# A change to a kernel

A Trainium2 kernel in raw Bass. Each change is traced through the code before it is run; then its result is given, and at the end why.

## The inputs

From the reference program:

~~~python
D_MODEL = 1024
BATCH = 1
SEQ = 256
DEPTH = 2
GRID_W = 64
CTX_LEN = 256
N_MIXERS = 3
D_FF = 2816
N_MOD = 9
EPS = 1e-6
SSD_D_INNER = 2 * D_MODEL
SSD_HEAD_DIM = 64
SSD_N_HEADS = SSD_D_INNER // SSD_HEAD_DIM
SSD_N_GROUPS = 4
SSD_D_STATE = 128
SSD_CONV_W = 5
SSD_CHUNK = 128
SSD_GN = SSD_N_GROUPS * SSD_D_STATE
SSD_CONV_DIM = SSD_D_INNER + 2 * SSD_GN
SSD_IN_DIM = SSD_D_INNER + SSD_CONV_DIM + 2 * SSD_N_HEADS
POOL_WINDOWS = (2, 4, 8, 16)
POOL_GROUPS = 4
POOL_GROUP_DIM = D_MODEL // POOL_GROUPS
HY_ORDER = 2
HY_SHORT_W = 3
HY_EMB_DIM = 33
HY_BANDS = (HY_EMB_DIM - 1) // 2
HY_FILTER_HIDDEN = 64
HY_MAX_DECAY = math.log(1e-2) / 0.3
HY_MIN_DECAY = math.log(1e-2) / 1.5
MIX_WIDTH = 2 * D_MODEL
HEAD_DIM = 128
HGRN_WIDTH = MIX_WIDTH // 2
NSA_WIDTH = MIX_WIDTH - HGRN_WIDTH
HGRN_HEADS = HGRN_WIDTH // HEAD_DIM
NSA_HEADS = NSA_WIDTH // HEAD_DIM
NSA_KV_GROUPS = 2
NSA_HEADS_PER_GROUP = NSA_HEADS // NSA_KV_GROUPS
KV_WIDTH = NSA_KV_GROUPS * HEAD_DIM
def setup_inputs(seed=0):
    out = dict(first_inputs(seed))
    for name, value in second_inputs(seed + 1).items():
        if name != "x":
            out[name + "_2"] = value
    return out
def setup_inputs(seed=0):
    import zlib
    import numpy as np
    out = dict(_drawn_inputs(seed))
    spreads = {}
    factors = {'pool_b': 3.416, 'cmp_pos_k_2': 8.0, 'cmp_b1_k_2': 64.0, 'cmp_b1_v_2': 8.0}
    for name, (base, spread) in spreads.items():
        noise = np.random.default_rng([zlib.crc32(name.encode()), seed]).standard_normal(out[name].shape)
        drawn = base * np.exp(spread * noise) if base else spread * noise
        out[name] = __import__('jax').numpy.asarray(drawn.astype(out[name].dtype))
    for name, factor in factors.items():
        out[name] = (out[name] * factor).astype(out[name].dtype)
    return out
~~~

## The kernel

This version passes the check below. Parts that the changes do not touch are left out, as marked.

~~~python
from contextlib import ExitStack
import numpy as np
import concourse.bass as bass
from concourse import mybir
F32 = mybir.dt.float32
F32R = mybir.dt.float32r
U8 = mybir.dt.uint8
ALU = mybir.AluOpType
ACT = mybir.ActivationFunctionType
AX = mybir.AxisListType
P = 128
T = 256
TT = T // P
D = 1024
KB = D // P
# ... lines 16 to 19 left out
EPS = 1e-6
# ... lines 21 to 36 left out
CMP_BLOCK, CMP_STRIDE = 32, 16
NCMP = (T - CMP_BLOCK) // CMP_STRIDE + 1
ROT = 32
# ... lines 40 to 43 left out
ADA_CHUNKS = N_MOD * D // 256
# ... lines 45 to 51 left out
G = {}
_n = 0
for _name, _count in STREAM:
    G[_name] = _n
# ... lines 56 to 58 left out
NORMS = ["ctx_f0", "lat_f0", "ctx_ssd", "lat_ssd", "lat_f1", "l1_f0", "l1_pool", "l1_f1",
         "pre0", "post0", "pre1", "post1"]
N = {name: i for i, name in enumerate(NORMS)}
SPLIT_NORMS = [n for n in NORMS if n not in ("post0", "post1")]
NSP = {name: i for i, name in enumerate(SPLIT_NORMS)}
BY_TOKEN = {"lat_ssd": 3, "lat_f1": 3, "l1_f0": 3, "l1_pool": 3, "l1_f1": 4, "pre0": 2, "post0": 3,
# ... lines 65 to 68 left out
X_STAGES = ["load", "ffn0", "ffn1", "ssd_out", "ffn2", "ffn3", "pool", "ffn4", "final", "out0", "out1"]
XD = {name: 8 * (i + 1) for i, name in enumerate(X_STAGES)}
# ... lines 71 to 87 left out
def shape_constants():
    ident = np.eye(P, dtype=np.float32)
# ... lines 90 to 131 left out
def two_block_kernel(nc, a, out):
    ctx = ExitStack()
    with ctx:
        base = 16512
        KIB = 1024
# ... lines 137 to 149 left out
        u_hi, u_lo = u_hl[:, 0, :, :], u_hl[:, 1, :, :]
        scratch_at = top[0]
        scratch = fixed("scratch", [P, KB, T])
# ... lines 153 to 160 left out
        zero_col = fixed("zero_col", [P, 1])
        root_table = fixed("root_table", [P, 1])
        fold_cols = fixed("fold_cols", [P, KB, 2])
        fold_g = fixed("fold_g", [P, KB])
# ... lines 165 to 171 left out
        def over(name, shape, off, dt=F32):
            assert off + int(np.prod(shape[1:])) * (1 if dt == U8 else 4) <= room, (name, off, room)
            return nc.alloc_sbuf_tensor_at(name, shape, dt, offset=region + off)
# ... lines 175 to 181 left out
        both = streams[:, :, 0:2 * KB * T].rearrange("p s (h k t) -> p s h k t", h=2, k=KB)
# ... lines 183 to 191 left out
        rstd = [over(f"rstd{i}", [P, T], (62 + i) * KIB) for i in range(2)]
# ... lines 193 to 228 left out
        hq = over("hgrn_q", [P, H2, T], 0)
        hb = over("hgrn_b", [P, H2, T], 8 * KIB)
        hk = over("hgrn_k", [P, H2, T], 16 * KIB)
# ... lines 232 to 256 left out
        pt0 = over("pt_keys0", [P, H2, T], 72 * KIB)
        pt1 = over("pt_keys1", [P, H2, P], 80 * KIB)
# ... lines 259 to 264 stand in the diff
        keep_f, keep_b = consts[:, P:2 * P], consts[:, P + T:2 * P + T]
        causal = consts[:, P + 2 * T:2 * P + 2 * T]
# ... lines 267 to 273 left out
        def col(name):
            tile, at, n = ROWS[name]
            return cols[:, tile * P + at:tile * P + at + n]
        bank = [ctx.enter_context(nc.psum_tensor(f"bank{i}", [P, 512], F32)) for i in range(8)]
# ... lines 278 to 285 left out
        lo_done = [ctx.enter_context(nc.semaphore(f"lo_done{i}")) for i in range(SLOTS)]
        ada_in = [ctx.enter_context(nc.semaphore(f"ada_in{i}")) for i in range(ADA_FIRST)]
# ... lines 288 to 294 stand in the diff
             "conv_in", "conv_done", "conv_silu", "turned", "lat_kept", "ctx_kept", "state_done", "state_kept",
             "skip_done", "off_done", "off_added", "cb_done", "cb_kept", "cb_masked", "z_kept", "seg_done", "e_done", "m_done",
             "diag_done", "y_added", "gated", "g_root", "g_norm", "g_turned", "g_hi_kept", "g_ready")
        make("pool_first", "pool_kept", "pool_done", "pool_cols")
        make("proj_kept", "lev_diff", "lev_exp", "lev_ready", "lev_done", "lev_kept", "off_kept", "attn_zero", "lb_diff", "lb_exp",
# ... lines 300 to 306 left out
        S = sem
# ... lines 308 to 315 left out
        FFNS = [("ffn0", 0, 0), ("ffn1", 0, 0), ("ffn2", 0, 1), ("ffn3", 1, 0), ("ffn4", 1, 1)]
# ... lines 317 to 319 left out
        PROJ = ([(1024 + 256 * i, 256, False) for i in range(4)] + [(256 * i, 256, False) for i in range(4)]
                + [(2048 + 256 * i, 256, True) for i in range(4)]
                + [(5120, 256, False), (5376, 256, False), (5632, 256, False), (6144, 256, False),
                   (5888, 256, True), (6400, 256, True)]
# ... lines 324 to 329 stand in the diff
        DIAG_AT, AV_AT = 9, 27
        ROPE_AT = [16, 17, 22, 23, 24, 25]
# ... lines 332 to 334 left out
        row_src = {"ada_b0": a["ada_b"].rearrange("l (r p) -> (l r) p", p=P)[0:P],
# ... lines 336 to 339 left out
                   "pre": a["pre_norm_2"].rearrange("l (k p) -> (l k) p", p=P),
# ... lines 341 to 352 left out
        def _(sp):
            def load(c, src, n, j=0):
# ... lines 355 to 357 left out
                dst = raw[slot][:, 0:n]
                if len(src.shape) == 3:
                    dst = dst.rearrange("p (k n) -> p k n", k=src.shape[1])
                sp.dma_start(dst, src).then_inc(landed[slot], 16)
# ... lines 362 to 424 left out
        def _(pool):
            def load_ada(q, slot, layer):
                src = kxn(a["ada_w"][layer])[:, :, bass.ds((q - layer * ADA_CHUNKS) * 256, 256)]
                pool.dma_start(ada[slot][:, :, :], src).then_inc(ada_in[slot], 16)
            def load_ada_half(pair, half, layer):
                src = kxn(a["ada_w"][layer])[:, 4 * half:4 * half + 4,
# ... lines 431 to 489 left out
            pool.wait_ge(S["x_done"], XD["ssd_out"])
# ... lines 491 to 496 left out
            for l in range(DEPTH):
                pool.wait_ge(S["x_done"], XD["final"] if l == 0 else XD["out0"])
                pool.memset(attn[:, :, :, :], 0.0).then_inc(S["attn_zero"], 1)
                pool.wait_ge(S["scan_done"], l + 1)
                for lev, half in enumerate(LEVELS):
# ... lines 502 to 506 left out
                    pool.tensor_tensor(bv[:, :, 1, :], hv_[:, :, 1, :], ref, ALU.subtract).then_inc(S["lev_diff"], 1)
                    pool.tensor_tensor(bv[:, :, 0, :], ref, hv_[:, :, 0, :], ALU.subtract).then_inc(S["lev_diff"], 1)
                pool.wait_ge(S["av_done"], 4 * (l + 1))
                for kv in range(2):
                    pool.memset(win[kv][:, :, :, NCMP:16], 0.0).then_inc(S["win_made"], 1)
                    for half in range(2):
                        n0 = CMP_STRIDE * half
                        pos = col("pos_v" if kv else "pos_k")[:, CMP_BLOCK * l + n0:CMP_BLOCK * l + n0 + CMP_STRIDE]
                        src = kvc[:, kv, :, :].rearrange("p g (n b) -> p b g n", b=CMP_STRIDE)[:, :, :, half:half + NCMP]
# ... lines 516 to 519 left out
        def _(pe):
# ... lines 521 to 524 left out
            def take(c, j=0):
                pe.wait_ge(lo_done[c % SLOTS], c // SLOTS + 1 + j)
            def norm(name, bk=3):
                n = N[name]
                for k in range(KB):
                    pe.wait_ge(S["squares"], KB * n + k + 1)
# ... lines 531 to 536 stand in the diff
                    pe.wait_ge(S["fold_cols"], 3)
                for k in range(KB):
                    pe.wait_ge(S["squares"], KB * n + k + 1)
                    for tile in range(TT):
                        dst = b[:, 2 * tile:2 * tile + 2] if fold else b[:, tile:tile + 1]
                        m = pe.matmul(dst, scratch[:, k, tile * P:(tile + 1) * P],
# ... lines 543 to 548 stand in the diff
                                  rstd[n % 2][:, tile:tile + 1].to_broadcast([P, P]), ident, start=True, stop=True)
                m.then_inc(S["rstd_spread"], 1)
            def ada_sums(slots, loads, bk, by_half):
                for slot in slots:
                    pe.wait_ge(ada_in[slot], 16 * loads)
                for k in range(KB):
                    for blk in range(4):
# ... lines 556 to 559 left out
                        m = pe.matmul(bank[bk][strip:strip + 32, 0:P], scv[:, k, :], w,
# ... lines 561 to 564 left out
            def ada_turn(pair, bk, at, buf):
                pe.wait_ge(S["ada_rows"], pair + 1)
                pe.transpose(bank[bk][:, at:at + P], ada_rows[buf][:, :], ident).then_inc(S["ada_turned"], 1)
            def ada_turn_one(pair):
                pe.wait_ge(S["ada_done"], pair + 1)
                for blk in range(4):
# ... lines 571 to 597 stand in the diff
                                k == 0, k == KB - 1)
                return m
            def project_tokens(c, bk, n, uh, ul):
                take(c)
                wh, wl = chunk(c, KB, n)
                for tile in range(TT):
                    t = slice(tile * P, (tile + 1) * P)
                    for k in range(KB):
                        m = mm3(bank[bk][:, tile * n:(tile + 1) * n], uh[:, k, t], ul[:, k, t], wh[:, k, :],
                                wl[:, k, :], k == 0, k == KB - 1)
                return m
            def ffn(i, beside=None):
                name, l, s = FFNS[i]
                g = G[name]
                uh, ul = (uc_hi, uc_lo) if i == 0 else (u_hi, u_lo)
                m0 = ADA_FIRST // 2 + (ADA_FFN // 2) * i
                pairs = FP * i
                def hidden(c, bk, u_from=None, j=0, between=None):
                    take(c, j)
                    if u_from is not None:
                        first_products(c, bk, uh, ul, u_from).then_inc(S["chunk_used"], 1)
# ... lines 619 to 627 left out
                    m.then_inc(S["chunk_used"], 1)
# ... lines 629 to 687 left out
            for t in range(ROW_TILES):
                n = P if t < ROW_TILES - 1 else LAST_ROWS
                dst = bank[t // 4][:, (t % 4) * P:(t % 4) * P + n]
# ... lines 691 to 935 left out
            def turn_probs(l, br, n):
# ... lines 937 to 941 left out
                for hh in range(4):
                    h = 4 * half + hh
                    src = (pr0[:, h, :], pr1[:, h, 0:P], pr1[:, h, P:T])[part]
# ... lines 945 to 957 left out
            def compress(l, i):
# ... lines 959 to 961 left out
                if i % 2 == 0:
                    pe.wait_ge(S["proj_kept"], NP_ * l + 29 + kv)
# ... lines 964 to 968 left out
                m.then_inc(S["chunk_used"], 1)
            def sum_parts(l, kv):
                pe.wait_ge(S["cmp_parts"], 2 * l + kv + 1)
                n = 0
                for r in range(2):
                    for s in range(2):
                        m = pe.matmul(bank[5 + kv][:, 256:288], cmp_parts[0:64, kv, r * P:(r + 1) * P],
                                      ident[0:64, 32 * s:32 * s + 32], start=n == 0, stop=n == 3)
                        n += 1
                m.then_inc(S["cmp_summed"], 1)
            def rope(l, r):
                src = ksw[0:ROT, r, :, :] if r < 2 else nq[0:ROT, 2 * (r - 2):2 * (r - 2) + 2, :]
                pe.wait_ge(S["proj_kept"], NP_ * l + (15, 16, 19, 20, 21, 22)[r])
                if r or l:
                    pe.wait_ge(S["rope_done"], 6 * l + r)
# ... lines 984 to 997 stand in the diff
                    if i >= 3:
# ... lines 999 to 1007 stand in the diff
                    if i == DIAG_AT:
                        level(l, -1)
# ... lines 1010 to 1106 left out
                for o in range(4):
                    for kh in range(2):
# ... lines 1109 to 1112 left out
                        if o == 3 and kh == 0:
                            pe.wait_ge(S["squares"], 8 * N[f"post{l}"] + 2)
                        out_chunk(G[f"out{l}"] + 2 * o + kh, o, kh, o % 3, fin_hi, fin_lo)
                norm_by_token(f"post{l}")
            pe.wait_ge(S["x_done"], XD["out1"])
# ... lines 1118 to 1124 left out
        def _(act):
            def hi(c, slot, loads, n=CH, first=False):
                act.wait_ge(landed[slot], 16 * loads)
                if not first:
                    act.wait_ge(S["chunk_used"], c - 2)
                nc.scalar.activation(whi[slot][:, 0:n], raw[slot][:, 0:n], ACT.Copy).then_inc(S["hi_done"], 1)
            def hi_at(c):
                if c < CHUNKS:
                    hi(c, c % SLOTS, c // SLOTS + 1, CHUNK_FLOATS.get(c, CH), c < SLOTS)
            def squares(name, src, ready):
                if name not in ("ctx_f0", "lat_f0", "ctx_ssd"):
                    nc.scalar.activation(root_table[:, :], zero_col[:, :], ACT.Sqrt)
# ... lines 1137 to 1142 stand in the diff
                n = N[name]
                act.wait_ge(S["stat_done"], n + 1)
# ... lines 1145 to 1152 stand in the diff
            def shifted(l, s, v):
                return lambda k: mods[l][:, 8 * 3 * s + k, v:v + 1]
            def ffn(i, beside=None):
                g = G[FFNS[i][0]]
# ... lines 1157 to 1159 left out
                def silu(j, c):
                    act.wait_ge(S["chunk_used"], c + 1)
                    nc.scalar.activation(hs[:, :], bank[0][:, :], ACT.Silu).then_inc(S["silu_done"], 1)
                def h_rounded(j, to=h_hi):
                    act.wait_ge(S["mult_done"], pairs + j)
                    nc.scalar.activation(to[:, :, :].rearrange("p k t -> p (k t)"), hf[:, :], ACT.Copy)\
# ... lines 1166 to 1189 left out
            nc.scalar.activation(scv[:, :, 0], col("c"), ACT.Silu).then_inc(S["silu_c"], 1)
            nc.scalar.activation(scv[:, :, 1], col("c_ctx"), ACT.Silu).then_inc(S["silu_c"], 1)
# ... lines 1192 to 1286 left out
            def group_roots(g0, g1):
                act.wait_ge(S["act_step"], 2 * g1)
                nc.scalar.activation(small[:, 24 + 2 * g0:24 + 2 * g1], small[:, 16 + 2 * g0:16 + 2 * g1], ACT.Sqrt,
                                     bias=EPS, scale=1.0 / 512).then_inc(S["g_root"], 1)
            def g_rounded(u):
                act.wait_ge(S["g_turned"], u + 1)
                for kk in range(2):
                    k = 2 * u + kk
                    nc.scalar.activation(g_hi[:, k, :], bank[G_BANKS[u % 4]][:, kk * T:(kk + 1) * T], ACT.Identity,
                                         scale=col("ssd_norm")[:, k:k + 1], bias=0.0).then_inc(S["g_hi_kept"], 1)
# ... lines 1297 to 1337 left out
            for l in range(DEPTH):
                for i, name in enumerate(("cmp_w2_k_2", "cmp_w2_v_2")):
                    act.dma_start(w2[:, l, i, :], a[name][l]).then_inc(S["w2_in"], 16)
            for g in range(len(WINDOWS)):
                if g < len(WINDOWS) - 1:
                    act.wait_ge(S["pool_first"], g + 1)
                else:
                    act.wait_ge(S["chunk_used"], G["pool"] + 1)
                nc.scalar.activation(pq[:, :, g, :], bank[4 + g][:, :].rearrange("p (t n) -> p t n", t=TT), ACT.Copy)\
                    .then_inc(S["pool_kept"], 1)
            squares("l1_f1", x, after("pool"))
            root("l1_f1")
            rounded("l1_f1", u_hi, shifted(1, 2, 0))
            ffn(4)
# ... lines 1352 to 1358 stand in the diff
                    nc.scalar.activation(r[:, 0:TT], r[:, 12:12 + TT], ACT.Sqrt).then_inc(S["root_done"], 1)
                    act.wait_ge(S["fold_sum"], 3)
                    nc.scalar.activation(r[:, 4:4 + TT], r[:, 16:16 + TT], ACT.Sqrt, bias=EPS, scale=1.0 / D)\
# ... lines 1362 to 1379 stand in the diff
                    if i == 4:
                        act.wait_ge(S["hgrn_step_v"], 3 * l + 1)
                        nc.scalar.activation(scratch[:, :, :], scratch[:, :, :], ACT.Exp).then_inc(S["hgrn_step_a"], 1)
                        act.wait_ge(S["hgrn_step_a"], 3 * l + 1)
                        nc.scalar.activation(qk[:, :, :], scratch[:, :, :], ACT.Ln, bias=1.0)\
                            .then_inc(S["hgrn_step_a"], 1)
                    if i == 5:
                        act.wait_ge(S["hgrn_step_v"], 3 * l + 3)
                        nc.scalar.activation(hk[:, :, :], hk[:, :, :], ACT.Exp).then_inc(S["hgrn_step_a"], 1)
                        if l:
                            nc.scalar.activation(qk[:, :, :], scratch[:, :, :], ACT.Exp).then_inc(S["hgrn_step_a"], 1)
                    if i == 6 and l:
                        act.wait_ge(S["hgrn_step_v"], 3 * l + 4)
                        nc.scalar.activation(scratch[:, :, :], qk[:, :, :], ACT.Ln).then_inc(S["hgrn_step_a"], 1)
# ... lines 1394 to 1398 left out
                    if i == LEVEL_AT(0):
                        act.wait_ge(S["lev_done"], (NL + 1) * l + 2)
                        for b in range(2):
                            nc.scalar.activation(attn_off[:, 4 * b:4 * b + 4, :].rearrange("p h t -> p (h t)"),
                                                 bank[b][:, :], ACT.Copy).then_inc(S["off_kept"], 1)
                    if i == AV_AT:
                        for b in range(4):
                            act.wait_ge(S["av_done"], 4 * l + b + 1)
                            nc.scalar.activation(o_h[:, 2 * b:2 * b + 2, :].rearrange("p h t -> p (h t)"),
                                                 bank[b][:, :], ACT.Copy).then_inc(S["o_kept"], 1)
                            nc.scalar.activation(scratch[:, 2 * b:2 * b + 2, :].rearrange("p h t -> p (h t)"),
                                                 bank[b][:, :], ACT.Square).then_inc(S["o_sq"], 1)
# ... lines 1411 to 1432 left out
                def keep_turned(br, n):
# ... lines 1434 to 1439 left out
                    into = (pt0[:, h0:h0 + 4, 0:P], pt0[:, h0:h0 + 4, P:T], pt1[:, h0:h0 + 4, :])[part]
# ... lines 1441 to 1446 left out
                def hidden_silu(kv):
# ... lines 1448 to 1450 left out
                    nc.scalar.activation(hid[:, :, :].rearrange("p g n -> p (g n)"),
                                         bank[5 + kv][:, 256:288], ACT.Silu,
                                         bias=col("b1_v" if kv else "b1_k")[:, l:l + 1]).then_inc(S["cmp_silu"], 1)
# ... lines 1454 to 1496 left out
                for o in range(4):
                    for kh in range(2):
                        i = 35 + 2 * o + kh
                        if kh:
                            act.wait_ge(S["chunk_used"], c0 + i + 1)
                            nc.scalar.activation(y_out[:, 2 * o:2 * o + 2, :].rearrange("p k t -> p (k t)"),
                                                 bank[o % 3][:, :], ACT.Copy).then_inc(S["out_kept"], 1)
                            for blk in range(2):
                                nc.scalar.activation(scratch[:, 2 * o + blk, :], bank[o % 3][:, blk * T:(blk + 1) * T],
                                                     ACT.Square).then_inc(S["squares"], 1)
# ... lines 1507 to 1509 left out
            for n in (0, 2):
                act.wait_ge(S["x_out_turned"], n + 1)
                nc.scalar.activation(x_out[:, n // 2, 0:512], bank[4 + n][:, :], ACT.Copy).then_inc(S["x_out_kept"], 1)
        @block.vector
        def _(ve):
            steps = [0]
            def step():
                steps[0] += 1
                return steps[0]
# ... lines 1519 to 1523 left out
            def lo_at(c):
                if c < CHUNKS:
                    lo(c, CHUNK_FLOATS.get(c, CH))
            def recip(name):
                n = N[name]
                ve.wait_ge(S["root_done"], n + 1)
                c = slice(0, TT if name in BY_TOKEN else T)
                ve.reciprocal(rstd[n % 2][:, c], rms[n % 2][:, c]).then_inc(S["recip_done"], 1)
            def spread(name):
                if name not in BY_TOKEN:
                    ve.wait_ge(S["recip_done"], N[name] + 1)
                    return rstd[N[name] % 2][:, :]
                ve.wait_ge(S["rstd_spread"], NBT[name] + 1)
                return bank[BY_TOKEN[name]][:, T:2 * T]
            def modulation(l, s, v):
                ve.wait_ge(S["mods_done"], ADA_CHUNKS * l + 4 * (3 * s + 2))
                at = 8 * (3 * s + 1)
                g0 = 8 * (3 * l + s)
# ... lines 1542 to 1554 stand in the diff
                                                dst_hi[:, b, :].bitcast(F32), ALU.add, ALU.subtract)\
# ... lines 1556 to 1561 stand in the diff
            def ada_keep(pair):
                ve.wait_ge(S["ada_turned"], pair + 1)
                ve.tensor_tensor(mods_all[:, bass.ds(4 * pair, 4), :],
                                 bank[3][:, 0:P].rearrange("p (b v) -> p b v", v=32)[:, :, 0:2],
                                 cols[:, bass.ds(4 * pair, 4)].unsqueeze(2).to_broadcast([P, 4, 2]), ALU.add)\
# ... lines 1567 to 1588 left out
            def ffn(i, beside=None):
                name, l, s = FFNS[i]
                g = G[name]
                dst, v = (xc, 1) if i == 0 else (x, 0)
                m0 = ADA_FIRST // 2 + (ADA_FFN // 2) * i
                pairs = FP * i
                def mult(j, used=None, hh=h_hi, hl=h_lo):
                    ve.wait_ge(S["silu_done"], pairs + j)
                    ve.wait_ge(S["chunk_used"], g + 3 * j - 1 if used is None else used)
# ... lines 1598 to 1634 left out
                lo_at(g + 3 * FP + 1)
                ve.wait_ge(S["mods_done"], ADA_CHUNKS * l + 4 * (6 * s + 3))
                at = 8 * (6 * s + 2)
                ve.tensor_scalar(gate[:, :], mods[l][:, at:at + 8, v], 0.5, None, ALU.mult).then_inc(S["dve_step"], 1)
                ve.wait_ge(S["dve_step"], step())
                for b in range(KB):
                    if b < 6:
                        ve.wait_ge(S["y_done"], 3 * i + b // 2 + 1)
                    else:
                        ve.wait_ge(S["chunk_used"], g + 3 * FP)
# ... lines 1645 to 1650 stand in the diff
            ve.tensor_copy(cols[:, 4 * P:4 * P + LAST_ROWS], bank[1][:, 0:LAST_ROWS]).then_inc(S["cols_done"], 1)
            for n in range(8):
                ve.wait_ge(S["x_turned"], n + 1)
                pr = n % 4
                ve.tensor_copy((xc, x)[n // 4][:, 2 * pr:2 * pr + 2, :].rearrange("p k t -> p (k t)"),
                               bank[4 + pr][:, :]).then_inc(S["x_done"], 1)
# ... lines 1657 to 1673 left out
            def masks():
                ve.wait_ge(S["mask_in"], 16)
                ve.tensor_copy(level_mask[:, :, :], mask_in[:, :, :]).then_inc(S["dve_step"], 1)
                step()
                ve.memset(fold_cols[:, :, 0], 1.0).then_inc(S["fold_cols"], 1)
                ve.tensor_tensor(fold_cols[:, :, 1], col("final_g"), col("final_g"), ALU.mult).then_inc(S["fold_cols"], 1)
                ve.tensor_tensor(fold_g[:, :], col("final_g"), col("pre")[:, 0:KB], ALU.mult).then_inc(S["fold_cols"], 1)
                ve.tensor_tensor(lbc[:, 0, :], lg[:, 0, :], lg[:, 1, :], ALU.max).then_inc(S["dve_step"], 1)
# ... lines 1682 to 1686 left out
                ve.tensor_tensor(lbc[:, 0, :], e2[:, 0, :], e2[:, 1, :], ALU.add).then_inc(S["dve_step"], 1)
# ... lines 1688 to 1693 left out
                ve.tensor_tensor(lbc[:, 0, :], e2[:, 0, :], e2[:, 1, :], ALU.add).then_inc(S["dve_step"], 1)
                ve.wait_ge(S["dve_step"], step())
                ve.tensor_tensor(e2[:, 1, :], lbc[:, 0, :], e2[:, 0, :], ALU.subtract).then_inc(S["dve_step"], 1)
                ve.wait_ge(S["dve_step"], step())
                ve.tensor_scalar(e2[:, 1, :], e2[:, 1, :], 0.0, None, ALU.max).then_inc(S["dve_step"], 1)
                ve.wait_ge(S["dve_step"], step())
                ve.tensor_scalar(lbc[:, 0, :], e2[:, 1, :], 2.0 ** -64, None, ALU.max).then_inc(S["dve_step"], 1)
                ve.tensor_scalar(lbc[:, 1, :], e2[:, 1, :], -1.0, 1.0, ALU.mult, ALU.add).then_inc(S["dve_step"], 1)
# ... lines 1702 to 1728 left out
            ve.tensor_scalar(t3, e_, 2.0, None, ALU.add).then_inc(S["dve_step"], 1)
# ... lines 1730 to 1732 left out
            ve.tensor_tensor(z_, e_, t3, ALU.mult).then_inc(S["dve_step"], 1)
            ve.wait_ge(S["dve_step"], step())
            ve.tensor_tensor(z2, z_, z_, ALU.mult).then_inc(S["dve_step"], 1)
            ve.wait_ge(S["dve_step"], step())
            ve.tensor_scalar(pl, z2, 1.0 / 15, None, ALU.mult).then_inc(S["dve_step"], 1)
            for odd in (13, 11, 9, 7, 5, 3):
                ve.wait_ge(S["dve_step"], step())
                ve.scalar_tensor_tensor(pl, pl, 1.0 / odd, z2, ALU.add, ALU.mult).then_inc(S["dve_step"], 1)
            ve.wait_ge(S["dve_step"], step())
            ve.scalar_tensor_tensor(pl, pl, 1.0, z_, ALU.add, ALU.mult).then_inc(S["dve_step"], 1)
            ve.tensor_scalar(t1, v_, 0.0, None, ALU.max).then_inc(S["dve_step"], 1)
# ... lines 1744 to 1746 left out
            ve.scalar_tensor_tensor(dt, pl, 2.0, t1, ALU.mult, ALU.add).then_inc(S["dve_step"], 1)
            ve.wait_ge(S["dve_step"], step())
            ve.tensor_scalar(t1, dt, acol[R, 2:3], -1.0, ALU.mult, ALU.mult).then_inc(S["dve_step"], 1)
# ... lines 1750 to 1756 left out
            ve.tensor_copy(q_rows[RF, :], sum_f[:, 0:T]).then_inc(S["dve_step"], 1)
            ve.memset(acol[RF, 3:4], 0.0).then_inc(S["dve_step"], 1)
            ve.tensor_copy(acol[RB, 3:4], sum_b[:, T - 1:T]).then_inc(S["dve_step"], 1)
# ... lines 1760 to 1771 left out
            def ctx_keep(i):
                xi = i - 4
                src = bank[2][:, :].rearrange("p (t n) -> p t n", t=TT)
# ... lines 1775 to 1792 left out
            def conv(i):
# ... lines 1794 to 1798 left out
                for w in range(CONV_W):
                    if w:
                        ve.wait_ge(S["dve_step"], steps[0])
                    for blk in range(2):
                        acc = cacc[:, blk, 0:ns, :]
                        src = cpad[i % 2][:, blk, 0:ns, w:w + T]
# ... lines 1805 to 1841 left out
                        ve.tensor_tensor(yg, yg, tmp_off[:, (n - 1) % 2, :], ALU.add).then_inc(S["dve_step"], 1)
# ... lines 1843 to 1955 left out
                ve.tensor_tensor(x[:, b, :], x[:, b, :], scratch[:, b, :], ALU.add).then_inc(S["x_done"], 1)
# ... lines 1957 to 1960 left out
            def folded_recip():
                n = N["pre0"]
                r, b = rms[n % 2], bank[BY_TOKEN["pre0"]][:, 0:2 * TT].rearrange("p (t s) -> p t s", s=2)
                ve.wait_ge(S["stat_done"], n + 1)
                ve.tensor_scalar(r[:, 8:8 + TT], b[:, :, 0], EPS / D, EPS * EPS, ALU.mult, ALU.add)\
                    .then_inc(S["fold_sum"], 1)
                ve.wait_ge(S["fold_sum"], 1)
                ve.scalar_tensor_tensor(r[:, 12:12 + TT], b[:, :, 1], 1.0 / D, r[:, 8:8 + TT], ALU.mult, ALU.add)\
                    .then_inc(S["fold_sum"], 1)
                ve.tensor_copy(r[:, 16:16 + TT], b[:, :, 0]).then_inc(S["fold_sum"], 1)
                recip("pre0")
                ve.wait_ge(S["final_root"], 1)
                ve.reciprocal(rstd[n % 2][:, 4:4 + TT], r[:, 4:4 + TT]).then_inc(S["final_recip"], 1)
            def final_x():
                ve.wait_ge(S["final_spread"], 1)
                for k in range(KB):
                    ve.scalar_tensor_tensor(x[:, k, :], bank[3][:, 0:T], col("final_g")[:, k:k + 1], x[:, k, :],
                                            ALU.mult, ALU.mult).then_inc(S["x_done"], 1)
            def softmax_scale(l, total, w, gate_):
                ve.tensor_scalar(w, total, 1e-30, None, ALU.max).then_inc(S["dve_step"], 1)
# ... lines 1981 to 1983 left out
                ve.wait_ge(S["proj_kept"], NP_ * l + 23)
                ve.tensor_tensor(w, w, gate_, ALU.mult).then_inc(S["dve_step"], 1)
# ... lines 1986 to 1988 left out
            def rope(t, sin, cos, ps, shape):
                tmp = rtmp[:, 0:shape[1], 0:shape[2]]
                ve.tensor_tensor(tmp, ps, sin.unsqueeze(1).to_broadcast(shape), ALU.mult).then_inc(S["dve_step"], 1)
                ve.tensor_tensor(t, t, cos.unsqueeze(1).to_broadcast(shape), ALU.mult).then_inc(S["dve_step"], 1)
# ... lines 1993 to 1995 left out
            def keep_level(l, i):
# ... lines 1997 to 2001 left out
                for b in range(4):
                    ve.copy_predicated(flat[:, 4 * b:4 * b + 4, :],
# ... lines 2004 to 2021 stand in the diff
                        if i == LEVEL_AT(lev) + 1:
                            keep_level(l, lev)
                    for lev in range(NL):
                        if i == LEVEL_AT(lev) - 1:
                            bv = halves((qk, scratch)[lev % 2], LEVELS[lev])
                            ve.wait_ge(S["lev_exp"], NL * l + lev + 1)
                            ve.wait_ge(S["proj_kept"], kept + 8)
                            ve.tensor_tensor(bv[:, :, 1, :], bv[:, :, 1, :], halves(hq, LEVELS[lev])[:, :, 1, :], ALU.mult)
                            ve.tensor_tensor(bv[:, :, 0, :], bv[:, :, 0, :], halves(hk, LEVELS[lev])[:, :, 0, :], ALU.mult)\
                                .then_inc(S["lev_ready"], 1)
                    if i == NP_ - 1:
                        ve.wait_ge(S["proj_kept"], kept + 27)
# ... lines 2034 to 2046 left out
                    if i == 4:
                        ve.wait_ge(S["proj_kept"], kept + 4)
                        ve.scalar_tensor_tensor(scratch[:, :, :], hk[:, :, :], -1.0, hk[:, :, :], ALU.mult, ALU.min)\
                            .then_inc(S["hgrn_step_v"], 1)
                    if i == 5:
                        ve.wait_ge(S["hgrn_step_a"], aa + 2)
                        ve.scalar_tensor_tensor(scratch[:, :, :], hk[:, :, :], 0.0, qk[:, :, :], ALU.min, ALU.subtract)\
                            .then_inc(S["hgrn_step_v"], 1)
                        ve.wait_ge(S["hgrn_step_v"], va + 2)
                        ve.tensor_tensor(hk[:, :, :], scratch[:, :, :], hk[:, :, :], ALU.subtract)\
                            .then_inc(S["hgrn_step_v"], 1)
                    if i == 6 and l:
                        ve.wait_ge(S["hgrn_step_a"], aa + 4)
# ... lines 2060 to 2107 left out
                def keep_turned(br, n):
# ... lines 2109 to 2114 left out
                    into = (pt0[:, h0:h0 + 4, 0:P], pt0[:, h0:h0 + 4, P:T], pt1[:, h0:h0 + 4, :])[part]
# ... lines 2116 to 2135 left out
                ve.tensor_reduce(c_max, sc, AX.X, ALU.max).then_inc(S["dve_step"], 1)
                ve.wait_ge(S["dve_step"], step())
                ve.tensor_scalar(c_max, c_max, -1e20, None, ALU.max).then_inc(S["dve_step"], 1)
# ... lines 2139 to 2143 left out
                ve.tensor_reduce(c_sum, pc, AX.X, ALU.add).then_inc(S["dve_step"], 1)
# ... lines 2145 to 2173 left out
                for hp in range(4):
                    hs2 = slice(2 * hp, 2 * hp + 2)
                    ve.wait_ge(S["fin_hi_done"], 8 * l + 4 + hp + 1)
                    ve.tensor_tensor(fin_lo[:, H2 + 2 * hp:H2 + 2 * hp + 2, :], scratch[:, hs2, :],
                                     fin_hi[:, H2 + 2 * hp:H2 + 2 * hp + 2, :].bitcast(F32), ALU.subtract)\
                        .then_inc(S["fin_done"], 1)
                for i in range(35, 42):
                    lo_at(c0 + i + 3)
                recip(f"post{l}")
                n = N[f"post{l}"]
                r = spread(f"post{l}")
                for k in range(KB + 1):
                    if k < KB:
                        ve.scalar_tensor_tensor(scratch[:, k, :], r, col("post")[:, 8 * l + k:8 * l + k + 1],
                                                y_out[:, k, :], ALU.mult, ALU.mult).then_inc(S["scaled"], 1)
                    if k:
# ... lines 2190 to 2195 stand in the diff
_INS = ("x", "c", "ctx", "c_ctx", "ada_w", "ada_b", "norm_g", "ffn_w_gate", "ffn_w_up", "ffn_w_down", "ssd_w_in",
        "ssd_conv_w", "ssd_conv_b", "ssd_a_log", "ssd_dt_bias", "ssd_d", "ssd_norm_g", "ssd_w_out", "pool_w", "pool_b",
        "pool_scale", "final_g", "pre_norm_2", "post_norm_2", "w_in_2", "hgrn_lb_logits_2", "hgrn_out_norm_2",
# ... lines 2199 to 2214 left out
~~~

## The check

Each version is built for the chip and then run in the instruction-level simulator with its race detector on. The run must end, and the outputs must be finite and agree with the reference within bounds. A version can fail by a data race, a semaphore race, a deadlock, NaN or inf, wrong values, a read of memory that it has not written, or a refusal by the build. The simulator fills memory that was never written with NaN and refuses most reads of bytes that still belong to an earlier tile.

## Change 1, to the kernel above

~~~diff
--- before.py
+++ after.py
@@ -259,6 +259,9 @@
         ptc = over("pt_cmp", [P, H2, T], 16 * KIB)
         prc = over("p_cmp", [P, TT, H2, 16], 84 * KIB)
         y_out = over("y_out", [P, KB, T], 72 * KIB)
+        ax_hl = over("ax_hl", [P, 2, KB, T], 32 * KIB, F32R)
+        ax_hi, ax_lo = ax_hl[:, 0, :, :], ax_hl[:, 1, :, :]
+        late_rstd = over("late_rstd", [P, T], 71 * KIB)
         x_out = over("x_out", [P, TT, D], 24 * KIB)
         ident = consts[:, 0:P]
         rtmp = consts[0:ROT, P:P + 2 * T].rearrange("p (g t) -> p g t", t=T)
@@ -288,7 +291,7 @@
         make("hi_done", "chunk_used",
              "ada_half", "ada_done", "ada_rows", "ada_acc", "ada_turned", "mods_done", "silu_c",
              "cols_turned", "cols_done", "x_turned", "x_done",
-             "squares", "stat_done", "root_done", "fold_cols", "fold_sum", "final_root", "final_recip", "final_spread", "recip_done", "rstd_spread", "scaled", "u_hi_done", "u_done",
+             "squares", "stat_done", "root_done", "fold_cols", "fold_sum", "final_root", "final_recip", "final_spread", "recip_done", "rstd_spread", "ax_hi_done", "ax_done", "scaled", "u_hi_done", "u_done",
              "silu_done", "mult_done", "h_hi_done", "h_done", "y_done",
              "dve_step", "act_step")
         make("dt_taken", "dt_exp", "dt_cols", "tok_turned", "tok_done", "q_stored",
@@ -324,6 +327,7 @@
                 + [(4096 + 256 * i, 256, False) for i in range(4)] + [(6656, 24, True)]
                 + [(3072 + 256 * i, 256, False) for i in range(4)] + [(6680 + 256 * i, 256, False) for i in range(4)])
         NP_ = len(PROJ)
+        LATE = 4
         TURNS = [(0, 0), (0, 1), (1, 0), (2, 0), (1, 1), (2, 1)]
         NL = len(LEVELS)
         LEVEL_AT = lambda i: 11 + 2 * i
@@ -531,6 +535,9 @@
                     m = pe.matmul(bank[bk][:, 0:T], ones[:, :], scratch[:, k, :], start=k == 0, stop=k == KB - 1)
                 m.then_inc(S["stat_done"], 1)
             def norm_by_token(name):
+                token_stat(name)
+                token_spread(name)
+            def token_stat(name):
                 n, b = N[name], bank[BY_TOKEN[name]]
                 fold = name == "pre0"
                 if fold:
@@ -543,6 +550,8 @@
                                       fold_cols[:, k, :] if fold else ones[:, 0:1],
                                       start=k == 0 and tile == 0, stop=k == KB - 1, skip_group_check=True)
                 m.then_inc(S["stat_done"], 1)
+            def token_spread(name):
+                n, b = N[name], bank[BY_TOKEN[name]]
                 pe.wait_ge(S["recip_done"], n + 1)
                 for tile in range(TT):
                     m = pe.matmul(b[:, T + tile * P:T + (tile + 1) * P],
@@ -571,27 +580,29 @@
                     m = pe.matmul(bank[3][:, blk:blk + 1], ada_acc[:, blk * P:(blk + 1) * P], ones[:, 0:1],
                                   start=True, stop=True)
                 m.then_inc(S["ada_turned"], 1)
-            def first_products(c, bk, uh, ul, u_from):
+            def first_products(c, bk, uh, ul, u_from, hi_kept="u_hi_done", kept="u_done"):
                 wh, wl = chunk(c, KB, 256)
                 for k in range(KB):
-                    pe.wait_ge(S["u_hi_done"], u_from + k + 1)
+                    pe.wait_ge(S[hi_kept], u_from + k + 1)
                     for blk in range(2):
                         f = slice(blk * P, (blk + 1) * P)
                         o = bank[bk][:, blk * T:(blk + 1) * T]
                         pe.matmul(o, wh[:, k, f], uh[:, k, :], start=k == 0 and blk == 0, stop=False,
                                   skip_group_check=True)
                         pe.matmul(o, wl[:, k, f], uh[:, k, :], start=False, stop=False, skip_group_check=True)
-                    pe.wait_ge(S["u_done"], u_from + k + 1)
+                    pe.wait_ge(S[kept], u_from + k + 1)
                     for blk in range(2):
                         m = pe.matmul(bank[bk][:, blk * T:(blk + 1) * T], wh[:, k, blk * P:(blk + 1) * P], ul[:, k, :],
                                       start=False, stop=k == KB - 1, skip_group_check=True)
                 return m
-            def project(c, bk, uh, ul, u_from=None):
+            def project(c, bk, uh, ul, u_from=None, between=None):
                 take(c)
                 if u_from is not None:
                     return first_products(c, bk, uh, ul, u_from)
                 wh, wl = chunk(c, KB, 256)
                 for blk in range(2):
+                    if blk and between:
+                        between()
                     f = slice(blk * P, (blk + 1) * P)
                     for k in range(KB):
                         m = mm3(bank[bk][:, blk * T:(blk + 1) * T], wh[:, k, f], wl[:, k, f], uh[:, k, :], ul[:, k, :],
@@ -984,14 +995,15 @@
                 pe.matmul(bank[7][0:ROT, :], rot, src, start=True, stop=True).then_inc(S["roped"], 1)
             pe.wait_ge(S["w2_in"], 64)
             for l in range(DEPTH):
-                norm_by_token(f"pre{l}")
-                if l == 0:
-                    pe.wait_ge(S["final_recip"], 1)
-                    for tile in range(TT):
-                        m = pe.matmul(bank[3][:, tile * P:(tile + 1) * P],
-                                      rstd[N["pre0"] % 2][:, 4 + tile:5 + tile].to_broadcast([P, P]), ident,
-                                      start=True, stop=True)
-                    m.then_inc(S["final_spread"], 1)
+                def spread_late():
+                    token_spread(f"pre{l}")
+                    if l == 0:
+                        pe.wait_ge(S["final_recip"], 1)
+                        for tile in range(TT):
+                            m = pe.matmul(bank[3][:, tile * P:(tile + 1) * P],
+                                          rstd[N["pre0"] % 2][:, 4 + tile:5 + tile].to_broadcast([P, P]), ident,
+                                          start=True, stop=True)
+                        m.then_inc(S["final_spread"], 1)
                 g = G[f"proj{l}"]
                 kept = NP_ * l
                 for i, (_c, n, tok) in enumerate(PROJ):
@@ -999,9 +1011,18 @@
                         pe.wait_ge(S["proj_kept"], kept + i - 2)
                     if tok:
                         m = project_tokens(g + i, 4 + i % 3, n, u_hi, u_lo)
+                    elif i == 0:
+                        take(g)
+                        if l == 0:
+                            pe.wait_ge(S["x_done"], XD["ffn4"] - KB + 2)
+                        m = first_products(g, 4, ax_hi, ax_lo, 8 * l, "ax_hi_done", "ax_done")
+                    elif i < LATE:
+                        m = project(g + i, 4 + i % 3, ax_hi, ax_lo, None, spread_late if i == 1 else None)
                     else:
-                        m = project(g + i, 4 + i % 3, u_hi, u_lo, None if i else 8 * NSP[f"pre{l}"])
+                        m = project(g + i, 4 + i % 3, u_hi, u_lo, 8 * NSP[f"pre{l}"] if i == LATE else None)
                     m.then_inc(S["chunk_used"], 1)
+                    if i == 0:
+                        token_stat(f"pre{l}")
                     for lev in range(len(LEVELS)):
                         if i == LEVEL_AT(lev):
                             level(l, lev)
@@ -1137,6 +1158,14 @@
                 for k in range(KB):
                     act.wait_ge(S["x_done"], ready(k))
                     nc.scalar.activation(scratch[:, k, :], src[:, k, :], ACT.Square).then_inc(S["squares"], 1)
+            def squares_and_parts(l, ready):
+                nc.scalar.activation(root_table[:, :], zero_col[:, :], ACT.Sqrt)
+                g = col("pre")[:, 8 * l:8 * l + 8] if l else fold_g
+                for k in range(KB):
+                    act.wait_ge(S["x_done"], ready(k))
+                    nc.scalar.activation(ax_hi[:, k, :], x[:, k, :], ACT.Identity, scale=g[:, k:k + 1], bias=0.0)\
+                        .then_inc(S["ax_hi_done"], 1)
+                    nc.scalar.activation(scratch[:, k, :], x[:, k, :], ACT.Square).then_inc(S["squares"], 1)
             def after(stage):
                 return lambda k: XD[stage] - KB + k + 1
             def root(name, bk=3):
@@ -1145,8 +1174,8 @@
                 c = slice(0, TT if name in BY_TOKEN else T)
                 nc.scalar.activation(rms[n % 2][:, c], bank[BY_TOKEN.get(name, bk)][:, c], ACT.Sqrt, bias=EPS, scale=1.0 / D)\
                     .then_inc(S["root_done"], 1)
-            def rounded(name, dst, shift):
-                for k in range(KB):
+            def rounded(name, dst, shift, ks=range(KB)):
+                for k in ks:
                     act.wait_ge(S["scaled"], 8 * NSC[name] + k + 1)
                     nc.scalar.activation(dst[:, k, :], scratch[:, k, :], ACT.Identity, bias=shift(k))\
                         .then_inc(S["u_hi_done"], 1)
@@ -1352,7 +1381,9 @@
             def pairs_of(t, n=256):
                 return t[:, 0:TT * n].rearrange("p (t n) -> p t n", t=TT)
             for l in range(DEPTH):
-                squares(f"pre{l}", x, after("ffn4" if l == 0 else "out0"))
+                squares_and_parts(l, after("ffn4" if l == 0 else "out0"))
+                c0 = G[f"proj{l}"]
+                hi_at(c0 + 2)
                 if l == 0:
                     r = rms[N["pre0"] % 2]
                     act.wait_ge(S["fold_sum"], 2)
@@ -1362,18 +1393,22 @@
                         .then_inc(S["final_root"], 1)
                 else:
                     root(f"pre{l}")
-                rounded(f"pre{l}", u_hi, lambda k: zero_col[:, 0:1])
-                c0 = G[f"proj{l}"]
-                hi_at(c0 + 2)
-                dst = ([(hk[:, 2 * i:2 * i + 2, :], ACT.Copy) for i in range(4)]
-                       + [(hq[:, 2 * i:2 * i + 2, :], ACT.Copy) for i in range(4)]
+                hi_at(c0 + 3)
+                rounded(f"pre{l}", u_hi, lambda k: zero_col[:, 0:1], range(0, KB // 2))
+                hi_at(c0 + 4)
+                rounded(f"pre{l}", u_hi, lambda k: zero_col[:, 0:1], range(KB // 2, KB))
+                hi_at(c0 + 5)
+                hi_at(c0 + 6)
+                dst = ([None] * LATE + [(hq[:, 2 * i:2 * i + 2, :], ACT.Copy) for i in range(4)]
                        + [(hv[:, :, 256 * i:256 * i + 256], ACT.Copy) for i in range(4)]
                        + [(kvc[:, i, :, :], ACT.Copy) for i in range(2)] + [(ksw[:, i, :, :], ACT.Copy) for i in range(2)]
                        + [(vsw[:, i, :, :], ACT.Copy) for i in range(2)]
                        + [(nq[:, 2 * i:2 * i + 2, :], ACT.Copy) for i in range(4)] + [(gates[:, :, :], ACT.Sigmoid)]
                        + [(szh[:, 2 * i:2 * i + 2, :], ACT.Silu) for i in range(4)]
                        + [(snz[:, 2 * i:2 * i + 2, :], ACT.Silu) for i in range(4)])
-                for i, (into, fn) in enumerate(dst):
+                act.wait_ge(S["proj_kept"], NP_ * l + LATE)
+                for i in range(LATE, NP_):
+                    into, fn = dst[i]
                     act.wait_ge(S["chunk_used"], c0 + i + 1)
                     nc.scalar.activation(into, pairs_of(bank[4 + i % 3], PROJ[i][1]), fn).then_inc(S["proj_kept"], 1)
                     hi_at(c0 + i + 3)
@@ -1542,13 +1577,13 @@
                 ve.scalar_tensor_tensor(mod_a[:, :], mods[l][:, at:at + 8, v], 1.0, col("norm_g")[:, g0:g0 + 8],
                                         ALU.add, ALU.mult).then_inc(S["dve_step"], 1)
                 ve.wait_ge(S["dve_step"], step())
-            def apply(name, src, scale, shift, dst_hi, dst_lo):
+            def apply(name, src, scale, shift, dst_hi, dst_lo, k0=0, k1=KB):
                 r = spread(name)
-                for k in range(KB + 1):
-                    if k < KB:
+                for k in range(k0, k1 + 1):
+                    if k < k1:
                         ve.scalar_tensor_tensor(scratch[:, k, :], r, scale[:, k:k + 1], src[:, k, :],
                                                 ALU.mult, ALU.mult).then_inc(S["scaled"], 1)
-                    if k:
+                    if k > k0:
                         b = k - 1
                         ve.wait_ge(S["u_hi_done"], 8 * NSP[name] + k)
                         ve.scalar_tensor_tensor(dst_lo[:, b, :], scratch[:, b, :], shift(b),
@@ -1556,6 +1591,11 @@
                             .then_inc(S["u_done"], 1)
             def shifted(l, s, v):
                 return lambda k: mods[l][:, 8 * 3 * s + k, v:v + 1]
+            def part_rest(l, k):
+                g = col("pre")[:, 8 * l:8 * l + 8] if l else fold_g
+                ve.wait_ge(S["ax_hi_done"], 8 * l + k + 1)
+                ve.scalar_tensor_tensor(ax_lo[:, k, :], x[:, k, :], g[:, k:k + 1], ax_hi[:, k, :].bitcast(F32),
+                                        ALU.mult, ALU.subtract).then_inc(S["ax_done"], 1)
             def ada_copy(pair, bk, buf):
                 ve.wait_ge(S["ada_done"], pair + 1)
                 ve.tensor_copy(ada_rows[buf][:, :], bank[bk][:, 0:P]).then_inc(S["ada_rows"], 1)
@@ -1645,6 +1685,10 @@
                     ve.scalar_tensor_tensor(dst[:, b, :], bank[4 + b // 2][:, (b % 2) * T:(b % 2 + 1) * T],
                                             gate[:, b:b + 1], dst[:, b, :], ALU.mult, ALU.add)\
                         .then_inc(S["x_done"], 1)
+                    if i == 4 and b:
+                        part_rest(0, b - 1)
+                if i == 4:
+                    part_rest(0, KB - 1)
             ve.wait_ge(S["set_up"], 4)
             ve.wait_ge(S["cols_turned"], ROW_TILES)
             ve.tensor_copy(cols[:, 0:4 * P], bank[0][:, :]).then_inc(S["cols_done"], 1)
@@ -2004,18 +2048,36 @@
                                        level_mask[:, which, :].unsqueeze(1).to_broadcast([P, 4, P]),
                                        bank[b][:, :].rearrange("p (u q) -> p u q", u=4)).then_inc(S["lev_kept"], 1)
             for l in range(DEPTH):
+                c0 = G[f"proj{l}"]
+                kept = NP_ * l
+                va, aa = 3 * l, 3 * l
+                def keep_late(i):
+                    ve.wait_ge(S["chunk_used"], c0 + i + 1)
+                    ve.tensor_tensor(hk[:, 2 * i:2 * i + 2, :], bank[4 + i % 3][:, :].rearrange("p (h t) -> p h t", h=2),
+                                     late_rstd[:, :].unsqueeze(1).to_broadcast([P, 2, T]), ALU.mult).then_inc(S["proj_kept"], 1)
+                def apply_pre(k0, k1):
+                    apply(f"pre{l}", x, col("pre")[:, 8 * l:8 * l + 8] if l else fold_g, lambda k: zero_col[:, 0:1],
+                          u_hi, u_lo, k0, k1)
+                lo_at(c0 + 2)
                 if l == 0:
                     folded_recip()
                 else:
                     recip(f"pre{l}")
-                apply(f"pre{l}", x, col("pre")[:, 8 * l:8 * l + 8] if l else fold_g, lambda k: zero_col[:, 0:1], u_hi, u_lo)
-                c0 = G[f"proj{l}"]
-                kept = NP_ * l
-                va, aa = 3 * l, 3 * l
-                lo_at(c0 + 2)
-                if l == 0:
-                    final_x()
-                for i in range(NP_):
+                ve.tensor_copy(late_rstd[:, :], spread(f"pre{l}")).then_inc(S["dve_step"], 1)
+                ve.wait_ge(S["dve_step"], step())
+                keep_late(0)
+                apply_pre(0, KB // 2)
+                lo_at(c0 + 3)
+                keep_late(1)
+                apply_pre(KB // 2, KB)
+                keep_late(2)
+                lo_at(c0 + 4)
+                keep_late(3)
+                lo_at(c0 + 5)
+                lo_at(c0 + 6)
+                for i in range(LATE, NP_):
+                    if l == 0 and i == 2 * LATE:
+                        final_x()
                     if i == DIAG_AT + 1:
                         keep_level(l, -1)
                     for lev in range(1, NL):
@@ -2190,6 +2252,10 @@
                         ve.wait_ge(S["scaled"], 8 * NSC[f"post{l}"] + k)
                         ve.tensor_tensor(x[:, k - 1, :], x[:, k - 1, :], scratch[:, k - 1, :], ALU.add)\
                             .then_inc(S["x_done"], 1)
+                    if k > 1 and l == 0:
+                        part_rest(1, k - 2)
+                if l == 0:
+                    part_rest(1, KB - 1)
             for n in (1, 3):
                 ve.wait_ge(S["x_out_turned"], n + 1)
                 ve.tensor_copy(x_out[:, n // 2, 512:D], bank[4 + n][:, :]).then_inc(S["x_out_kept"], 1)
~~~

### Trace

1. The diff, hunk by hunk.
- Buffers: `ax_hl` at 32 KiB (F32R), `late_rstd` at 71 KiB.
- Semaphores `ax_hi_done`, `ax_done`; constant `LATE = 4`.
- PE: `norm_by_token` split into `token_stat` and `token_spread`; `first_products` takes semaphore names; `project` takes `between`.
- PE projection loop: chunks 0..3 read `ax_*`, chunk 4 takes the streamed `u_*` path, the statistic follows chunk 0, the spreads sit inside chunk 1.
- ACT: `squares_and_parts`, partial `rounded`, moved `hi_at`, `proj_kept` loop from 4.
- VE: partial `apply`, `part_rest` in ffn4 and after post0, `keep_late`, moved `lo_at`, `final_x` at i = 8.

2. Sizes. `ax_hl` is 2*8*256*4 = 16384 bytes, so 32..48 KiB. `late_rstd` is 1024 bytes, so 71..72 KiB. Printed neighbours: hq 0..8, hb 8..16, hk 16..24, x_out 24..32, rstd 62..64, y_out and pt0 72..80. None meets the new ranges. The ffn `h_*`, `hv`, `qk`, `attn` and `fin_*` offsets are left out. No total moves, since `over` asserts against `room`.

3. Arithmetic. The first four projections are linear in u = x * g * r[t]. `ax_hi + ax_lo` holds x*g, with g = `fold_g` at l = 0 and `pre[8:16]` at l = 1, the same scale `apply` uses. `keep_late` multiplies [P,2,T] by r[t] along T. PROJ 0..3 all have tok False, so T is the free axis and the factor is on the right axis. Exact up to rounding.

4. Do the ax writers and readers match? ACT waits `x_done`, writes `ax_hi[k]`, increments to 8l+k+1. `part_rest` waits `ax_hi_done` for 8l+k+1, which also covers VE's own fresh x[k]. PE waits both per k from 8l. In ffn4, b = 1 gives rest 0, b = 7 gives rest 6, the tail gives 7. After post0, k = 2 gives 0, k = 8 gives 6, the tail 7. Eight per layer; `if l == 0` feeds layer 1 once. Counts close.

5. Is `fold_g` ready for ACT? ACT has no wait on `fold_cols`. VE writes it in `masks()`, and ACT waits for an `x_done` raised by a later VE instruction. The Trainium skill's PSUM page calls the VectorE queue strict FIFO, and engine-attached updates fire on completion, so a later VE completion stands behind the write provided `masks()` runs before ffn4's tail. Its call is left out.

6. Bank 4 at l = 0. Ffn4 reads `bank[4 + b // 2]`, so bank 4 serves b = 0 and 1. PE waits `XD["ffn4"] - KB + 2`, exactly those two. Banks 5 and 6 are written at i = 1, 2, after `ax_done` 8, when every ffn4 x block is done. At i = 3 bank 4 returns behind `proj_kept` kept+1, raised by `keep_late(0)`. At i = 4 bank 5 stands behind kept+2. At l = 1, `ax_done` above 8 needs out0's x, hence a finished post0 norm.

7. Deadlock, by running the start at c0. Chunks c0 and c0+1 were split before (ffn4 ends with `lo_at(g + 3*FP + 1)`; in layer 0 the last `lo_at(c0+44)` is the next c0+1, since 31 + 4 + 8 = 43).
- ACT `hi_at(c0+2)` needs `chunk_used` c0: met. VE `lo_at(c0+2)` follows.
- PE finishes chunk 0, then `token_stat`. ACT root, VE recip and, at l = 0, `final_recip` follow. PE runs half of chunk 1, spreads, and ends it.
- ACT `hi_at(c0+3)` needs c0+1: met. VE copies the spread, does `keep_late(0)`, then four applies; ACT's `rounded` 0..3 runs against them.
- VE `lo_at(c0+3)`; `keep_late(1)` needs c0+2: chunk 1 done. ACT `hi_at(c0+4)` needs c0+2, then rounds 4..7 against VE's second half.
- `keep_late(2)` needs chunk 2, split already. `lo_at(c0+4)` has its hi. `keep_late(3)` needs chunk 3, whose lo exists and whose kept+1 is raised.
- `hi_at(c0+5)` needs c0+3, `hi_at(c0+6)` needs c0+4: both met. ACT then waits `proj_kept` +4, raised by VE without ACT.
No cycle. The ACT loop resumes at c0+7. The VE loop's own `lo_at` line is left out.

8. Partial `apply`. The second half has k from 4 to 8: at k = 5 the rest is for b = 4, waiting `u_hi_done` +5. ACT rounds 4 for `scaled` +5. Totals are 8 each, as later waits expect.

9. `proj_kept` now has two raisers. VE raises 1..4, ACT waits for 4 and raises 5..31. At l = 1 VE's first comes after `chunk_used` of layer 1, far past layer 0's last. Values stay monotone and ordered.

10. Scratch and PSUM in the norm. VE's `scratch` writes need root, which needs `stat_done`, which follows PE's reads of scratch. `late_rstd` is written from PSUM, guarded by a `dve_step` pair with matching `step()`, and read in `keep_late`. That operation has one PSUM input and one SBUF input: legal. ACT's overlay writes begin after `proj_kept` 4, hence after PE's last read of ax and VE's last of `late_rstd`.

11. Is bank 3 safe with `final_x` at i = 8? PE writes it inside chunk 1, VE reads it at i = 8. PE's `level(l, -1)` comes after chunk 9 and may write bank 3. PE's printed waits there are `proj_kept` kept+7 and the lo of chunk 9, split by VE around i = 6: neither shows `final_x` finished. The waits inside `level` are left out, so this can neither be closed nor called a race.

12. Pool's `attn` memset waits `XD["final"]` at l = 0, now VE i = 8, after every ax read. `keep_level` first runs at i = 10, so no cycle shows. At l = 1 it waits only for `XD["out0"]`, when ax is live; its offset is left out. The wait on out0, whose last adds follow the y_out reads, fits an overlay on y_out but does not prove it.

13. `x` itself: `final_x` rewrites x after `apply_pre` and both ax passes. `x_done` keeps the order ffn4, final, out0, so XD values hold.

14. Weighing. No printed line shows a fault; counts, slots and the hand run close. The riskiest new access whose order is printed is chunk 0's write of bank 4 during ffn4's tail, closed by the `x_done` wait. The residual risks are a data race on bank 3 at the diagonal level, or on bytes 32..48 KiB against ffn4's h tiles or layer 1's `attn`. The forecast is a pass, with a data race as the chief alternative.

Verdict before the run: it passes the check (chance of passing: 66 in 100).

### Result

The version passed the check. It also gave the right result on a Trainium2 chip.

## Why change 1 passed

A near version failed with a data race:

~~~text
PsumBankConflict: PSUM bank conflict (core 0): PE WRITE(bank4) and the earlier DVE READ(bank4) both use PSUM bank 4, partitions 0-31, and nothing orders them: the earlier instruction is DVE instruction #1310 and engine PE is only synchronized with DVE instructions through #1309.
[cut]
~~~

From that version to this one:

~~~diff
--- before.py
+++ after.py
@@ -1014,4 +1014,6 @@
                     elif i == 0:
                         take(g)
+                        if l == 0:
+                            pe.wait_ge(S["x_done"], XD["ffn4"] - KB + 2)
                         m = first_products(g, 4, ax_hi, ax_lo, 8 * l, "ax_hi_done", "ax_done")
                     elif i < LATE:
~~~

The tightest place is bank 4 at the start of layer 0's projections. The tail of `ffn(4)` reads `bank[4 + b // 2]` on VectorE, so blocks b = 0 and b = 1 read bank 4, and each raises `x_done`. Chunk 0 now writes that bank from `first_products(g, 4, ax_hi, ax_lo, ...)`.

Apart from the `w2_in` wait ahead of the loop, `take(g)` and the added wait, its first matmul waits only for `ax_hi_done` 1. ScalarE raises that after `x_done` reaches `XD["ffn4"] - KB + 1`, which covers block 0 alone. The added `pe.wait_ge(S["x_done"], XD["ffn4"] - KB + 2)` covers block 1 as well.

The near version lacks exactly this wait. Its message reports a PE write of bank 4 against DVE read #1310, with PE synchronized through #1309; these are likely block 1 and block 0.

Before the change, chunk 0 read `u_hi` after the whole `pre0` norm, which needs all eight x blocks, so both reads were finished.

The deciding rule is that any two engines on one bank and quadrant must be ordered. The message applies it, and the Trainium skill's PSUM page states it. Banks 5 and 6 come later, after `ax_done` has reached 8.

The trace in hindsight. The forecast was right. Step 6 decided it: bank 4 serves b = 0 and 1, and `XD["ffn4"] - KB + 2` is exactly those two; step 14 named the same access and line. The recount of step 7 holds: 31 + 4 + 8 = 43 chunks, so `lo_at(c0+44)` is the next layer's chunk 1. Step 5 rested on the unseen call of `masks()`, step 11 on the waits inside `level`, and steps 2 and 12 on unprinted offsets. The simulator run found no race in any of these places; the chip run gave the right result, but does not by itself prove each order.

To carry over. When a projection is started before a norm that used to stand between it and the previous stage, count how many of the earlier engine's reads of its PSUM bank the new first wait covers. A wait for the first input block does not cover a bank that holds two blocks.
